# A change to a kernel

A Trainium2 kernel in raw Bass. Each change is traced through the code before it is run; then its result is given, and at the end why.

## The inputs

From the reference program:

~~~python
D_MODEL = 1024
BATCH = 1
SEQ = 256
DEPTH = 2
CHUNK = 64
Q_BLOCK = 128
CONV_DIM = D_MODEL // 2
CONV_WIDTH = 3
HG_HEADS = 4
HG_DK = 128
HG_DV = (D_MODEL // 2) // HG_HEADS
HG_FDIM = HG_HEADS * HG_DK
HG_WIDTH = HG_HEADS * HG_DV
SB_HEADS = 16
SB_HEAD_DIM = D_MODEL // SB_HEADS
SB_WIDTH = SB_HEADS * SB_HEAD_DIM
D_FF = 4 * D_MODEL
N_EVEN = (DEPTH + 1) // 2
N_ODD = DEPTH // 2
AB_IN = 3 * CONV_DIM + 2 * HG_FDIM + 2 * HG_WIDTH
AB_MIX = CONV_DIM + HG_WIDTH
AB_SPLITS = [CONV_DIM, 2 * CONV_DIM, 3 * CONV_DIM,
             3 * CONV_DIM + HG_FDIM, 3 * CONV_DIM + 2 * HG_FDIM,
             3 * CONV_DIM + 2 * HG_FDIM + HG_WIDTH]
EPS = 1e-6
SSM_GROUP = 16
N_GROUPS = D_MODEL // SSM_GROUP
SSM_STATE = 64
N_HEADS = 16
HEAD_DIM = D_MODEL // N_HEADS
ATTN_DIM = N_HEADS * HEAD_DIM
D_FF_2 = 4 * D_MODEL
N_A_LAYERS = DEPTH // 2
N_B_LAYERS = DEPTH - N_A_LAYERS
RMS_EPS = 1e-6
DT_MIN = 1e-3
DT_MAX = 1e-1
_drawn_inputs = setup_inputs
def setup_inputs(seed=0):
    out = dict(first_inputs(seed))
    for name, value in second_inputs(seed + 1).items():
        if name != "x":
            out[name + "_2"] = value
    return out
def setup_inputs(seed=0):
    import zlib
    import numpy as np
    out = dict(_drawn_inputs(seed))
    spreads = {}
    factors = {'norm_mix': 4.422,
     'norm_mlp': 20.273,
     'hg_norm': 64.0,
     'lb_logits': 6.332,
     'q_norm': 200.0,
     'k_norm': 200.0,
     'mix_norm_2': 60.011,
     'ssm_log_dt_2': 27.096,
     'ssm_a_re_2': 64.0,
     'ssm_a_im_2': 24.896,
     'ssm_b_re_2': 36.504,
     'ssm_b_im_2': 34.632,
     'ssm_c_re_2': 35.336,
     'ssm_c_im_2': 35.848,
     'kv_norm_2': 57.532,
     'mlp_norm_2': 31.239,
     'w_qkv': 5.119,
     'w_out_c': 5.06,
     'b_f_2': 7.678}
    for name, (base, spread) in spreads.items():
        noise = np.random.default_rng([zlib.crc32(name.encode()), seed]).standard_normal(out[name].shape)
        drawn = base * np.exp(spread * noise) if base else spread * noise
        out[name] = __import__('jax').numpy.asarray(drawn.astype(out[name].dtype))
    for name, factor in factors.items():
        out[name] = (out[name] * factor).astype(out[name].dtype)
    return out
~~~

## The kernel

This version passes the check below. Parts that the changes do not touch are left out, as marked.

~~~python
from contextlib import ExitStack
import numpy as np
import concourse.bass as bass
from concourse import mybir
F32 = mybir.dt.float32
F32R = mybir.dt.float32r
I32 = mybir.dt.int32
ALU = mybir.AluOpType
ACT = mybir.ActivationFunctionType
AX = mybir.AxisListType
P = 128
D = 1024
S = 256
KT = D // P
FF = 4 * D
CW = 2 * P
NB = S // P
EPS = 1e-6
UNITS = 6 * D // P
START_GROUPS = 4
ADA_COLS = 7 * 512 + P
MLP_CHUNKS = FF // CW
HG_HEADS = 4
HEADS = 16
HD = D // HEADS
ARENA = 24576
GROUPS = 64
GC = 16
# ... lines 29 to 31 left out
W = P + S
# ... lines 33 to 40 left out
Q_IN, Q_V0, Q_OUT0, Q_MLP0 = 0, 12, 14, 18
Q_QK, Q_V1, Q_OUT1, Q_MLP1 = 50, 58, 62, 66
# ... lines 43 to 46 left out
MLP_AT = (Q_MLP0, Q_MLP1, Q_MLP2, Q_MLP3)
# ... lines 48 to 51 left out
    def mark(self, *key):
        self.n += 1
        self.table[(self.name,) + key] = self.n
        return self.sem, 1
    def at(self, *key):
        return self.sem, self.table.get((self.name,) + key, 1)
    def last(self):
        return self.sem, self.n
# ... lines 60 to 65 left out
def write(nc, p, out, table):
    ctx = ExitStack()
    with ctx:
        pe, vec, act, pool, sp = nc.tensor, nc.vector, nc.scalar, nc.gpsimd, nc.sync
# ... lines 70 to 87 left out
        ident = sb("ident", [P, P])
        ones = sb("ones", [P, P])
        ones_h = sb("ones_h", [P, P])
        blk = sb("ones_blk", [P, P])
        eps16 = sb("eps_16th", [P, 1])
        eps = sb("eps", [P, 1])
# ... lines 94 to 96 left out
        rstd = sb("rstd", [P, S])
        gain = sb("gain", [P, KT])
        small = sb("small", [P, 64])
        arena = sb("arena", [P, ARENA])
# ... lines 101 to 103 left out
        ah = sb("mlp_hi", [P, 2 * S], F32R)
        al = sb("mlp_lo", [P, 2 * S], F32R)
        ptile = sb("params", [P, sum(w for _, w in PARAM_COLS)])
        PS = ctx.enter_context(nc.psum_tensor("PS", [P, 4096], F32))
        act_y = act_a
        par = {}
# ... lines 110 to 113 left out
        def bank(b, n=512):
            return PS[:, b * 512:b * 512 + n]
# ... lines 116 to 128 left out
        pool_step = signal("gpsimd_step")
        w_lo = signal("w_lo_ready")
        vec_mod = signal("modulation_ready")
        vec_norm = signal("vector_norm_step")
        vec_out = signal("vector_evacuated")
        vec_mlp = signal("vector_mlp_step")
        vec_mix = signal("vector_mixer_step")
        w_hi = signal("w_hi_ready")
        act_norm = signal("scalar_norm_step")
        ada_row = signal("ada_rows_copied")
        act_out = signal("scalar_evacuated")
        act_mlp = signal("scalar_mlp_step")
        act_mix = signal("scalar_mixer_step")
        w_used = signal("w_used")
# ... lines 143 to 146 left out
        pe_mix = signal("tensor_mixer_step")
# ... lines 148 to 151 left out
        u1, vt1, work1 = carve(16 * S, NB * D, ARENA - 16 * S - NB * D)
        qk1 = u1.rearrange("p (m t) -> p m t", m=16)
        vt1 = vt1.rearrange("p (b n) -> p b n", b=NB)
# ... lines 155 to 159 left out
        masks = [arena[:, ARENA - 1024 + n * P:ARENA - 1024 + (n + 1) * P] for n in range(8)]
# ... lines 161 to 205 left out
            pool.tensor_copy(masks[7], ident[:]).then_inc(*pool_step.mark("masks"))
# ... lines 207 to 225 left out
        def pe_group(g, row_bank=7):
            if g >= START_GROUPS + 1:
                pe.wait_ge(*ada_row.at(g - 1))
            for kh in range(2):
                t, here, n = ada_slot(g, kh)
                t = t.rearrange("p (a k n) -> p a k n", a=4, k=4)
                pe.wait_ge(here, 16 * n)
                for k in range(4):
                    for a in range(4):
                        m = pe.matmul(PS[32 * a:32 * a + 32, row_bank * 512:row_bank * 512 + P],
                                      cpad[:, 4 * kh + k, :], t[:, a, k, :], start=kh == 0 and k == 0,
                                      stop=kh == 1 and k == 3, skip_group_check=True, tile_position=(0, 32 * a))
                m.then_inc(*ada_read.mark(2 * (g - START_GROUPS) + kh))
        def act_rows(g, row_bank=7):
            act.wait_ge(*ada_read.at(2 * (g - START_GROUPS) + 1))
            if g >= 4:
                act.wait_ge(*ada_col.at(g - 4))
            act.activation(ada_rows[:, g % 4, :], bank(row_bank, P), ACT.Copy).then_inc(*ada_row.mark(g))
        def pe_columns(g, at=ADA_COLS):
            pe.wait_ge(*ada_row.at(g))
            pe.matmul(PS[:, at + 4 * g:at + 4 * g + 4], ada_rows[:, g % 4, :], ident[:, 0:97:32],
                      start=True, stop=True, skip_group_check=True).then_inc(*ada_col.mark(g))
        def vec_mod_add(a0, a1, at=ADA_COLS):
            vec.wait_ge(*ada_col.at(a1 // 4 - 1))
            vec.tensor_tensor(mod[:, a0:a1], PS[:, at + a0:at + a1], par["ada_b"][:, a0:a1],
                              ALU.add).then_inc(*vec_mod.mark(a1))
            vec.wait_ge(*vec_mod.last())
# ... lines 253 to 271 left out
        def pe_up(q, o_of, token_major=False, wide=False, first=None, apart=False, norm=None, free=False):
# ... lines 273 to 314 left out
        def half_bank(q, b=0):
            return lambda t: PS[:, (b + q % 2) * 512 + t * S:(b + q % 2) * 512 + (t + 1) * S]
        def pe_gemm(q0, n, evacuated, token_major=False, first=None, norm=None, after=None, free=False,
                    banks=None):
            for i in range(n):
# ... lines 320 to 322 left out
                pe_up(q, (banks or half_bank)(q), token_major, first=first if i == 0 else None,
                      norm=norm if i == 0 else None, free=free and i == n - 1)
                if after is not None and i in after:
                    after[i]()
        def act_copies(q0, n, dst, token_major=False, scale=None, before_last=None):
# ... lines 328 to 341 left out
        def vec_scaled(q0, n, dst, scale=None, before=None, after=None, b=0):
            for i in range(n):
# ... lines 344 to 347 left out
                vec.wait_ge(*w_used.at(q))
                o, z = dst[:, 2 * i:2 * i + 2, :], bank(b + q % 2).rearrange("p (a t) -> p a t", a=2)
                if scale is None:
                    m = vec.tensor_tensor(o, z, rstd2, ALU.mult)
                else:
                    m = vec.scalar_tensor_tensor(o, z, scale, rstd2, ALU.mult, ALU.mult)
# ... lines 354 to 363 stand in the diff
                for t in range(2):
                    tile = 2 * i + t
                    c = gate[:, tile:tile + 1] if gate is not None else one[:]
                    vec.scalar_tensor_tensor(x[:, tile, :], bank(q % 2)[:, t * S:(t + 1) * S], c,
                                             x[:, tile, :], ALU.mult, ALU.add).then_inc(
# ... lines 369 to 378 stand in the diff
            for k in range(KT):
                act_tile_hi(j, k, g, q0 + n - 1)
            for k in range(KT - per, KT):
                act_tile_square(j, k)
# ... lines 383 to 419 left out
        def split_of(j):
            return lambda k: act_norm.at(j, "hi", k), lambda k: vec_norm.at(j, "lo", k)
# ... lines 422 to 472 left out
        def pe_mlp(l, j, groups=None, between=None):
# ... lines 474 to 485 left out
            def down(q, c):
# ... lines 487 to 503 left out
                for i, (w, a) in enumerate(((wh, ah), (wh, al), (wl, ah))):
                    pe.wait_ge(*(act_mlp.at(l, c, "hi"), vec_mlp.at(l, c, "lo"), w_lo.at(q, 0))[i])
                    for kk in range(2):
# ... lines 507 to 510 left out
                        for n in range(KT):
                            m = pe.matmul(PS[:, n * S:(n + 1) * S], w[:, kk, n * P:(n + 1) * P],
                                          a[:, kk * S:(kk + 1) * S],
                                          start=c == 0 and kk == 0 and n % 2 == 0 and i == 0, stop=False,
                                          skip_group_check=True)
                m.then_inc(*w_used.mark(q))
            if l < 2:
                pe.wait_ge(*vec_norm.at(j, "shift lo"))
            up(q0, 0)
            for c in range(MLP_CHUNKS):
# ... lines 521 to 531 stand in the diff
            q0 = MLP_AT[l]
            def square(c):
                act.wait_ge(*vec_mlp.at(l, c, "evacuated"))
                if l < 2:
# ... lines 536 to 539 left out
                    act.wait_ge(*act_mlp.last())
# ... lines 541 to 549 left out
            for c in range(MLP_CHUNKS - 1):
# ... lines 551 to 553 left out
                if between is not None:
                    act_prep(q + 2)
                    square(c + 1)
# ... lines 557 to 564 stand in the diff
            split(MLP_CHUNKS - 1, q - 1)
            if q + 1 < TOTAL:
                act_prep(q + 1)
        def vec_mlp_program(l, j, between=None):
            q0 = MLP_AT[l]
            a2 = act_a[:].rearrange("p (a t) -> p a t", a=2)
            def evacuate(q, c):
                vec.wait_ge(*w_used.at(q))
# ... lines 573 to 602 left out
        def vec_mlp_end(l, j, gate, g=None):
# ... lines 604 to 737 left out
            def settle():
                vec.wait_ge(*vec_mix.last())
# ... lines 740 to 758 left out
        def vec_mixer0():
            lb, oml = small[:, 16:20], small[:, 20:24]
            def settle():
                vec.wait_ge(*vec_mix.last())
# ... lines 763 to 849 left out
            vec.wait_ge(*act_mix.at("hgrn root"))
            vec.reciprocal(kl[:, 0:S], kl[:, 0:S]).then_inc(*vec_mix.mark("hgrn rstd"))
            for h in range(HG_HEADS):
                vec.wait_ge(*pe_mix.at("hgrn spread", h))
                vec.tensor_tensor(heads(y_)[:, h, :], heads(y_)[:, h, :], hgrn_spread(h), ALU.mult).then_inc(
                    *vec_mix.mark("hgrn y", 4 + h))
            for m in range(4, 8):
# ... lines 857 to 877 stand in the diff
                act_prep(q + 1)
# ... lines 879 to 884 stand in the diff
                        act_wait_free(q, k)
                        act.activation(hh[:, k, :], xn[:, k, :], ACT.Identity, bias=shift[:, k:k + 1]).then_inc(
                            *act_norm.mark(2, "hi in full", k))
                if i < 8:
                    act.wait_ge(*vec_out.at(q))
# ... lines 890 to 905 stand in the diff
                        vec.scalar_tensor_tensor(hl[:, k, :], xn[:, k, :], shift[:, k:k + 1],
                                                 hh[:, k, :].bitcast(F32), ALU.add, ALU.subtract).then_inc(
                            *vec_norm.mark(2, "lo in full", k))
                if i < 8:
                    vec.wait_ge(*w_used.at(q))
                    b = qkv_bank(i, 0) + S
# ... lines 912 to 921 stand in the diff
            pe.matmul(o, vt[:, 0, h * HD:(h + 1) * HD], w_s0, start=True, stop=False, skip_group_check=True)
# ... lines 923 to 929 stand in the diff
            vec.wait_ge(*act_mix.at(name, "hi", pr))
# ... lines 931 to 1065 stand in the diff
            return t.rearrange("p (g c) -> p g c", g=GROUPS)
        def gic(t):
            return t.rearrange("p (g i c) -> p g i c", g=GROUPS, i=TAPS)
        to_out, toep, to_state = [arena[:, n * 8192:(n + 1) * 8192] for n in range(3)]
# ... lines 1070 to 1075 left out
        prod = adaf[:, 3072:4096]
        taps = prod
# ... lines 1078 to 1084 stand in the diff
        def act_ssm_steps():
            act.wait_ge(ssm_here, 48)
            act.activation(dt, ldt, ACT.Exp).then_inc(*act_mix.mark("ssm dt"))
        def act_ssm_rotations():
# ... lines 1089 to 1094 left out
        def vec_ssm_angles():
# ... lines 1096 to 1111 left out
            for part in (PI_A, PI_B, PI_C):
                vec.wait_ge(*vec_mix.last())
                vec.scalar_tensor_tensor(th, rn, -part, th, ALU.mult, ALU.add).then_inc(*vec_mix.mark())
            vec.wait_ge(*vec_mix.last())
# ... lines 1116 to 1118 left out
        def pool_settle():
            pool.wait_ge(*pool_step.last())
        def pool_inputs_to_states():
# ... lines 1122 to 1128 stand in the diff
            pool.memset(powr[0], 1.0)
            pool.memset(powi[0], 0.0).then_inc(*pool_step.mark())
# ... lines 1131 to 1156 left out
        TABLE_STEPS = 56
        def vec_table(n):
# ... lines 1159 to 1190 left out
            elif part == 0:
                vec.tensor_tensor(gic(to_out)[:, :, i, :], gc(cs), wide(powr[i + 1]), ALU.mult).then_inc(
                    *vec_mix.mark("table", n))
            elif part == 1:
                o = gic(to_out)[:, :, 7, :] if i < 7 else gc(csw)
                vec.tensor_tensor(o, gc(csw), wide(powi[i + 1]), ALU.mult).then_inc(*vec_mix.mark("table", n))
            else:
                o = gic(to_out)[:, :, 7, :] if i < 7 else gc(csw)
# ... lines 1199 to 1209 stand in the diff
                for n in range(8 * (c - 8), 8 * (c - 7)):
                    if n % 4 == 0 and c == 9:
                        pe.wait_ge(*act_mix.at("ssm taps", n // 4 - 2))
                    for a in range(4):
                        g = 4 * n + a
                        o = (6 + n // 4 % 2) * 512 + n % 4 * P
                        m = pe.matmul(PS[32 * a:32 * a + 32, o:o + P], xa_flat[:, g * GC:g * GC + 32],
                                      to_state[:, g * P:(g + 1) * P], start=True, stop=True, skip_group_check=True,
                                      tile_position=(0, 32 * a))
# ... lines 1219 to 1226 left out
            if 10 <= c <= 13:
                for n in range(4 * (c - 10), 4 * (c - 9)):
# ... lines 1229 to 1231 left out
                    else:
                        pe.wait_ge(*act_mix.at("ssm turned", n - 2))
                    for g in range(4):
                        m = pe.transpose(PS[:, b * 512 + g * P:b * 512 + (g + 1) * P],
# ... lines 1236 to 1241 stand in the diff
                    if c == 9:
                        act.wait_ge(*pe_mix.at("ssm taps", b - 2))
                    act.activation(tap_rows[:, b % 2 * 512:b % 2 * 512 + 512], bank(6 + b % 2), ACT.Copy).then_inc(
                        *act_mix.mark("ssm tap rows", b))
# ... lines 1246 to 1255 left out
        def pool_ssm_toeplitz():
# ... lines 1257 to 1261 left out
            for i in range(TAPS - 1):
                rows = (i + 1) * GC
# ... lines 1264 to 1406 left out
            def settle():
                vec.wait_ge(*vec_mix.last())
# ... lines 1409 to 1493 left out
        later, st = work2[:, 5 * W:5 * W + P], work2[:, 5 * W + P:5 * W + P + 32]
# ... lines 1495 to 1532 left out
            def settle():
                vec.wait_ge(*vec_mix.last())
# ... lines 1535 to 1562 left out
            def scores(h):
                po, pr = HD * (h % 2), h // 2
                if h >= 2:
                    pe.wait_ge(*act_mix.at("fox exp", h - 2))
                z = bank(h % 2)
                for c, w, b in ((0, P, 0), (P, S, 1)):
                    zb = z[:, c:c + w]
                    pe.matmul(zb, qk2[po:po + HD, pr, b * P:(b + 1) * P], qk2[po:po + HD, 8 + pr, 0:w],
                              start=True, stop=False, skip_group_check=True)
                    pe.matmul(zb, f_parts[po:po + 48, b * P:(b + 1) * P],
                              f_sel[po:po + 48, h:h + 1].to_broadcast([48, w]),
                              start=False, stop=False, skip_group_check=True)
                    pe.matmul(zb, f_sel[po:po + 48, 16 + h:17 + h].to_broadcast([48, P]), f_parts[po:po + 48, 0:w],
                              start=False, stop=False, skip_group_check=True)
                    m = pe.matmul(z[:, c + w - P:c + w], ident[:], later, start=False, stop=True,
                                  skip_group_check=True)
                m.then_inc(*pe_mix.mark("fox scores", h))
            def turned(h):
                wb = bank(2 + h % 2)
                pe.wait_ge(*vec_mix.at("fox scaled", h))
                if h >= 2:
                    pe.wait_ge(*act_mix.at("fox turned", h - 2))
                for c in (0, P, S):
                    m = pe.transpose(wb[:, c:c + P], we[h % 3][:, c:c + P], ident[:])
                m.then_inc(*pe_mix.mark("fox turned", h))
            def values(h):
                if h % 2 == 0 and h >= 4:
                    pe.wait_ge(*vec_mix.at("fox", "lo", h // 2 - 2))
                pe.wait_ge(*act_mix.at("fox turned", h))
                pe_attend_out("fox", h, fwt[h % 2][:, 0:S], fwt[h % 2][:, S:W], vt2)
# ... lines 1593 to 1685 left out
        gate1b, gate2b = mod[:, UNITS + 16:UNITS + 24], mod[:, UNITS + 40:UNITS + 48]
        SHIFTS = {1: mod[:, 24:32], 2: mod[:, UNITS:UNITS + 8], 3: mod[:, UNITS + 24:UNITS + 32]}
        NORMS = {1: gain, 2: gain, 3: gain,
# ... lines 1689 to 1696 left out
                w_here[q % 2], 16)
# ... lines 1698 to 1705 stand in the diff
                    sync_weights(g // 2)
# ... lines 1707 to 1719 left out
        def scalar_program():
# ... lines 1721 to 1735 left out
            act_mixer0()
# ... lines 1737 to 1752 stand in the diff
            act_ssm()
            act_glu()
            act_mlp_program(2, 5)
# ... lines 1756 to 1775 left out
        def vector_program():
# ... lines 1777 to 1792 left out
            vec_mod_add(16, 40)
            vec_gain(1, par["norm_mlp"][:, 0:KT], mod[:, 32:40])
# ... lines 1795 to 1809 stand in the diff
            vec_full(4, NORMS[4])
            vec_ssm()
            vec_glu(5, NORMS[5])
# ... lines 1813 to 1825 left out
        def tensor_program():
# ... lines 1827 to 1829 left out
            for g in range(START_GROUPS):
                pe_group(g, 2 + g)
                if g:
                    pe_columns(g - 1)
            pe_columns(START_GROUPS - 1)
# ... lines 1835 to 1844 stand in the diff
            pe_ssm()
            pe_gemm(Q_GLU, 8, vec_out.at, free=True, banks=lambda q: half_bank(q, 6),
                    first=(lambda k: act_mix.at("ssm hi", k), lambda k: vec_mix.at("ssm lo", k)))
# ... lines 1848 to 1892 left out
    both = lambda v: np.tile(v, 2)[:, None]
# ... lines 1894 to 1921 left out
~~~

## The check

Each version is built for the chip and then run in the instruction-level simulator with its race detector on. The run must end, and the outputs must be finite and agree with the reference within bounds. A version can fail by a data race, a semaphore race, a deadlock, NaN or inf, wrong values, a read of memory that it has not written, or a refusal by the build. The simulator fills memory that was never written with NaN and refuses most reads of bytes that still belong to an earlier tile.

## Change 1, to the kernel above

~~~diff
--- before.py
+++ after.py
@@ -354,10 +354,12 @@
                 m.then_inc(*vec_out.mark(q))
                 if after is not None and i in after:
                     after[i]()
-        def vec_residual(q0, j, gate, g):
+        def vec_residual(q0, j, gate, g, between=None):
             for i in range(4):
                 q = q0 + i
                 vec_prep(q + 1)
+                if between is not None and i in between:
+                    between[i]()
                 vec.wait_ge(*w_used.at(q))
                 if i == 3:
                     vec_tile_lo(j, 0, g)
@@ -369,10 +371,12 @@
                         *vec_norm.mark(j, "x", tile))
             for k in range(1, KT):
                 vec_tile_lo(j, k, g)
-        def act_residual(q0, j, g, n=4):
+        def act_residual(q0, j, g, n=4, between=None):
             per = KT // n
             for i in range(n):
                 act_prep(q0 + i + 1)
+                if between is not None and i in between:
+                    between[i]()
                 if i:
                     for k in range(per * (i - 1), per * i):
                         act_tile_square(j, k)
@@ -521,11 +525,10 @@
                 if c + 1 < MLP_CHUNKS:
                     up(q0 + 2 * c + 1, c + 1)
                 down(q0 + 2 * c + 2 if c + 1 < MLP_CHUNKS else q0 + 2 * c + 1, c)
-                if groups is not None and 1 <= c <= 14:
-                    if c % 2:
-                        pe_group(groups + c // 2)
-                    else:
-                        pe_columns(groups + c // 2 - 1)
+                if groups is not None and c - 1 in groups:
+                    pe_columns(groups[c - 1])
+                if groups is not None and c in groups:
+                    pe_group(groups[c])
                 if between is not None:
                     between(c)
         def act_mlp_program(l, j, groups=None, between=None):
@@ -557,8 +560,8 @@
                 else:
                     square(c + 1)
                     act_prep(q + 2)
-                if groups is not None and c % 2 and c <= 13:
-                    act_rows(groups + c // 2)
+                if groups is not None and c in groups:
+                    act_rows(groups[c])
                 if between is not None:
                     between(c)
             q = q0 + 2 * MLP_CHUNKS - 1
@@ -857,21 +860,61 @@
                 vec.wait_ge(*act_mix.at("hgrn hi", m))
                 vec.tensor_tensor(hl[:, m, :], heads(y_)[:, m - 4, :], hh[:, m, :].bitcast(F32),
                                   ALU.subtract).then_inc(*vec_mix.mark("hgrn lo", m))
+        MLP0_GROUPS = {1: 10, 3: 11, 5: 12, 7: 13, 9: 14, 11: 15, 12: 16, 13: 17}
+        QKV_GROUPS = {9: 18, 10: 19}
+        STICK_GROUPS = {0: 20, 2: 21, 4: 22, 6: 23}
         def qkv_bank(i, t):
             return (4 + 2 * (i % 2) + t) * 512
         def qkv_view(i):
+            if i >= 8:
+                return bank(4 + i % 2).rearrange("p (a n) -> p a n", a=2)
             return PS[:, 2048 + i % 2 * 1024:2048 + (i % 2 + 1) * 1024].rearrange("p (a n) -> p a n", a=2)[:, :, 0:S]
+        STRIPS_AT = {2: 0, 4: 1, 6: 2, 8: 3}
+        ROOT_AT = {3: 0, 5: 1, 7: 2, 9: 3}
+        RSTD_AT = {4: 0, 8: 1, 9: 2, 10: 3}
+        SPREAD_AT = {5: 0, 8: 1, 9: 2, 10: 3}
+        NORMED_AT = {6: 0, 9: 1, 10: 2, 11: 3}
+        def pair_of(n):
+            return qk1[:, 2 * n:2 * n + 2, :].rearrange("p m t -> p (m t)")
+        def head_sums(n):
+            return PS[:, 1024 + n * S:1024 + (n + 1) * S]
+        def pe_head_strips(n):
+            for a in range(4):
+                pe.wait_ge(*act_mix.at("stick squares", 2 * n + a // 2))
+                m = pe.matmul(head_sums(n)[32 * a:32 * a + 32, :], blk[:, 0:P:4],
+                              head_sq[n % 2][:, a * S:(a + 1) * S], start=True, stop=True, skip_group_check=True,
+                              tile_position=(0, 32 * a))
+            m.then_inc(*pe_mix.mark("stick sums", n))
+        def pe_head_spread(n):
+            pe.wait_ge(*vec_mix.at("stick rstd", n))
+            if n:
+                pe.wait_ge(*vec_mix.at("stick qk normed", n - 1))
+            for a in (0, 2, 1, 3):
+                m = pe.matmul(PS[:, a * S:(a + 1) * S], half_heads[32 * a:32 * a + 32, :],
+                              head_rs[n][32 * a:32 * a + 32, :], start=True, stop=True, skip_group_check=True,
+                              tile_position=(32 * a, 0))
+            m.then_inc(*pe_mix.mark("stick spread", n))
         def pe_qkv():
             pe.wait_ge(*vec_norm.at(2, "shift lo"))
             for i in range(12):
                 q = Q_QK + i
                 if i >= 2:
                     pe.wait_ge(*act_out.at(q - 2))
-                width = S + 2 if i < 8 else S
-                pe_up(q, lambda t: PS[:, qkv_bank(i, t):qkv_bank(i, t) + width], i >= 8, i < 8,
-                      {0: split_of(2), 8: (lambda k: act_norm.at(2, "hi in full", k),
-                                           lambda k: vec_norm.at(2, "lo in full", k))}.get(i),
-                      True, 2 if i == 0 else None, i == 7)
+                if i < 8:
+                    pe_up(q, lambda t: PS[:, qkv_bank(i, t):qkv_bank(i, t) + S + 2], wide=True,
+                          first=None if i else split_of(2), apart=True, norm=None if i else 2, free=i == 7)
+                else:
+                    pe_up(q, half_bank(q, 4), True,
+                          first=(lambda k: act_norm.at(2, "hi in full", k),
+                                 lambda k: vec_norm.at(2, "lo in full", k)) if i == 8 else None)
+                if i in STRIPS_AT:
+                    pe_head_strips(STRIPS_AT[i])
+                if i in SPREAD_AT:
+                    pe_head_spread(SPREAD_AT[i])
+                if i - 1 in QKV_GROUPS:
+                    pe_columns(QKV_GROUPS[i - 1])
+                if i in QKV_GROUPS:
+                    pe_group(QKV_GROUPS[i])
         def act_qkv(shift):
             for i in range(12):
                 q = Q_QK + i
@@ -879,6 +922,16 @@
                 if i == 0:
                     act_part(2)
                     act_root(2)
+                if i == 1:
+                    act.wait_ge(*w_used.at(Q_QK - 1))
+                    act.wait_ge(*pool_step.at("stick mask"))
+                    act.activation(ah[:, 0:P], ident[:], ACT.Copy)
+                    act.activation(ah[:, P:S], mask_f, ACT.Copy).then_inc(*act_mix.mark("stick mask"))
+                if i in ROOT_AT:
+                    n = ROOT_AT[i]
+                    act.wait_ge(*pe_mix.at("stick sums", n))
+                    act.activation(head_rs[n], head_sums(n), ACT.Sqrt, bias=eps[:]).then_inc(
+                        *act_mix.mark("stick root", n))
                 if i == 7:
                     for k in range(KT):
                         act.wait_ge(*vec_norm.at(2, "normed", k))
@@ -890,16 +943,36 @@
                     for t in range(2):
                         o = qk1[:, 2 * i + t, :]
                         m = act.activation(o, o, ACT.Identity, bias=shift_out(i)[:, t:t + 1])
+                    m.then_inc(*act_out.mark(q))
+                    if i >= 4:
+                        act.wait_ge(*pe_mix.at("stick sums", i // 2 - 2))
+                    act.wait_ge(*act_out.at(q))
+                    act.activation(head_sq[i // 2 % 2][:, i % 2 * 512:i % 2 * 512 + 512], pair_of(i),
+                                   ACT.Square).then_inc(*act_mix.mark("stick squares", i))
                 else:
                     act.wait_ge(*w_used.at(q))
-                    m = act.activation(vt1[:, :, (i - 8) * CW:(i - 7) * CW], qkv_view(i), ACT.Copy)
-                m.then_inc(*act_out.mark(q))
+                    act.activation(vt1[:, :, (i - 8) * CW:(i - 7) * CW], qkv_view(i), ACT.Copy).then_inc(
+                        *act_out.mark(q))
+                if i in QKV_GROUPS:
+                    act_rows(QKV_GROUPS[i])
         def vec_qkv(g, shift):
+            def settle():
+                vec.wait_ge(*vec_mix.last())
             for i in range(12):
                 q = Q_QK + i
                 vec_prep(q + 1)
                 if i == 0:
                     vec_rstd(2)
+                if i == 2:
+                    front, back = small[:, 50:51], small[:, 51:52]
+                    vec.tensor_reduce(front, ident[:].rearrange("p (n a c) -> p n a c", n=4, a=2)[:, :, 0, :], AX.XY,
+                                      ALU.add).then_inc(*vec_mix.mark())
+                    settle()
+                    vec.tensor_scalar(back, front, -1.0, 1.0, ALU.mult, ALU.add).then_inc(*vec_mix.mark())
+                    settle()
+                    for c, ind in ((0, front), (64, back)):
+                        vec.tensor_scalar(half_heads[:, c:c + 64], ones[:, 0:64], ind, float(D // 16), ALU.mult,
+                                          ALU.mult).then_inc(*vec_mix.mark())
                 if i == 7:
                     for k in range(KT):
                         vec.wait_ge(*act_norm.at(2, "hi in full", k))
@@ -912,10 +985,41 @@
                     vec.tensor_copy(shift_out(i), PS[:, b:b + 513:512])
                     vec.tensor_tensor(qk1[:, 2 * i:2 * i + 2, :], qkv_view(i), rstd2, ALU.mult).then_inc(
                         *vec_out.mark(q))
+                if i in NORMED_AT:
+                    n = NORMED_AT[i]
+                    vec.wait_ge(*pe_mix.at("stick spread", n))
+                    for j in range(2):
+                        two = pair_of(2 * n + j)
+                        vec.scalar_tensor_tensor(two, two, par["q_norm"] if n < 2 else par["k_norm"], bank(j),
+                                                 ALU.mult, ALU.mult).then_inc(*vec_mix.mark("stick qk normed", n))
+                if i in RSTD_AT:
+                    n = RSTD_AT[i]
+                    vec.wait_ge(*act_mix.at("stick root", n))
+                    vec.reciprocal(head_rs[n], head_rs[n]).then_inc(*vec_mix.mark("stick rstd", n))
                 if i in (3, 4, 5, 6):
                     for k in (2 * i - 6, 2 * i - 5):
                         vec.scalar_tensor_tensor(xn[:, k, :], x[:, k, :], g[:, k:k + 1], rstd[:], ALU.mult,
                                                  ALU.mult).then_inc(*vec_norm.mark(2, "normed", k))
+        WA, WB = 6144, 16384
+        bt = [arena[:, WA + n * W:WA + (n + 1) * W] for n in range(4)]
+        om = [arena[:, WA + (4 + n) * W:WA + (5 + n) * W] for n in range(4)]
+        late = arena[:, WA + 8 * W:WA + 9 * W]
+        mask_f, half_heads = [arena[:, WA + 9 * W + n * P:WA + 9 * W + (n + 1) * P] for n in range(2)]
+        prs = [arena[:, WB + n * (W + 2):WB + (n + 1) * (W + 2)] for n in range(2)]
+        swt = [arena[:, WB + 800 + n * W:WB + 800 + (n + 1) * W] for n in range(4)]
+        head_rs = [arena[:, WB + 2400 + n * S:WB + 2400 + (n + 1) * S] for n in range(4)]
+        head_sq = [arena[:, 22528 + n * 1024:23552 + n * 1024] for n in range(2)]
+        def pe_pair_out(name, pr, wt, vt):
+            for b in range(NB):
+                for n in range(2):
+                    h = 2 * pr + n
+                    if b == 0:
+                        pe.wait_ge(*act_mix.at(name + " turned", h))
+                    o = PS[HD * n:HD * n + HD, (6 + pr % 2) * 512 + b * P:(6 + pr % 2) * 512 + S]
+                    w = wt[h % 4]
+                    m = pe.matmul(o, vt[:, b, h * HD:(h + 1) * HD], w[:, S:W] if b else w[:, 0:S], start=b == 0,
+                                  stop=b == 1, skip_group_check=True, tile_position=(0, HD * n))
+            m.then_inc(*pe_mix.mark(name, "out", pr))
         def pe_attend_out(name, h, w_s0, w_s1, vt):
             po, pr = HD * (h % 2), h // 2
             o = PS[po:po + HD, (6 + pr % 2) * 512:(6 + pr % 2) * 512 + S]
@@ -923,7 +1027,7 @@
             pe.matmul(o[:, P:S], vt[:, 1, h * HD:(h + 1) * HD], w_s1, start=False, stop=True,
                       skip_group_check=True).then_inc(*pe_mix.mark(name, "out", h))
         def act_pair_hi(name, pr):
-            act.wait_ge(*pe_mix.at(name, "out", 2 * pr + 1))
+            act.wait_ge(*pe_mix.at(name, "out", pr if name == "stick" else 2 * pr + 1))
             src = PS[:, (6 + pr % 2) * 512:(6 + pr % 2) * 512 + S]
             act.activation(hh[:, pr, :], src, ACT.Copy).then_inc(*act_mix.mark(name, "hi", pr))
         def vec_pair_lo(name, pr):
@@ -931,135 +1035,100 @@
             src = PS[:, (6 + pr % 2) * 512:(6 + pr % 2) * 512 + S]
             vec.tensor_tensor(hl[:, pr, :], src, hh[:, pr, :].bitcast(F32), ALU.subtract).then_inc(
                 *vec_mix.mark(name, "lo", pr))
-        bt = [work1[:, n * W:(n + 1) * W] for n in (0, 1, 2)]
-        om = [work1[:, n * W:(n + 1) * W] for n in (3, 4)]
-        ST0 = 5 * W
-        prs = [work1[:, ST0 + n * (W + 2):ST0 + (n + 1) * (W + 2)] for n in (0, 1)]
-        ST1 = ST0 + 2 * (W + 2)
-        swt = [work1[:, ST1 + n * W:ST1 + (n + 1) * W] for n in (0, 1)]
-        late, keep = rstd, work1[:, ST1 + 2 * W:ST1 + 3 * W]
-        sq2 = [work1[:, 0:512], work1[:, 512:1024]]
-        rs2 = [work1[:, 1024:1536], work1[:, 1536:2048]]
-        def pair_of(n):
-            return qk1[:, 2 * n:2 * n + 2, :].rearrange("p m t -> p (m t)")
         def pool_stick():
-            pool.wait_ge(*vec_mix.at("stick masks begun"))
-            pool.affine_select(out=late[:, P:S], in_=late[:, P:S], compare_op=ALU.is_ge, fill=0.0,
-                               base=0, pattern=[[1, P]], channel_multiplier=-1)
-            for c in (0, S):
-                m = pool.affine_select(out=keep[:, c:c + P], in_=keep[:, c:c + P], compare_op=ALU.is_ge,
-                                       fill=0.0, base=-1, pattern=[[1, P]], channel_multiplier=-1)
-            m.then_inc(*pool_step.mark("stick masks"))
+            pool.wait_ge(*vec_norm.at(2, "x", 0))
+            pool.memset(mask_f, -1e30).then_inc(*pool_step.mark())
+            pool.wait_ge(*pool_step.last())
+            pool.affine_select(out=mask_f, in_=mask_f, compare_op=ALU.is_ge, fill=0.0, base=0, pattern=[[1, P]],
+                               channel_multiplier=-1).then_inc(*pool_step.mark("stick mask"))
+        def diagonal(z):
+            return z.rearrange("p (a b) -> p a b", b=S)[:, :, 0:P]
         def pe_stick(side):
-            for n in range(8):
-                pe.wait_ge(*act_mix.at("stick squares", n))
-                if n >= 2:
-                    pe.wait_ge(*act_mix.at("stick root", n - 2))
-                pe.matmul(bank(2 + n % 2), blk[:], sq2[n % 2], start=True, stop=True).then_inc(
-                    *pe_mix.mark("stick sums", n))
-            pe.wait_ge(*vec_mix.at("stick qk normed", 7))
-            def scores(h):
-                n, po, pr = h % 2, HD * (h % 2), h // 2
-                if h >= 2:
-                    pe.wait_ge(*act_mix.at("stick om", h - 2))
-                else:
-                    pe.wait_ge(*act_mix.at("stick root", 7))
-                z = bank(n)
-                pe.matmul(z[:, 0:P], qk1[po:po + HD, pr, 0:P], qk1[po:po + HD, 8 + pr, 0:P], start=True,
-                          stop=True, skip_group_check=True)
-                pe.matmul(z[:, P:W], qk1[po:po + HD, pr, P:S], qk1[po:po + HD, 8 + pr, :], start=True,
-                          stop=True, skip_group_check=True).then_inc(*pe_mix.mark("stick scores", h))
-            def turned(h):
-                wb = bank(2 + h % 2)
-                pe.wait_ge(*vec_mix.at("stick weights", h))
-                if h >= 2:
-                    pe.wait_ge(*vec_mix.at("stick turned", h - 2))
-                for c in (0, P, S):
-                    m = pe.transpose(wb[:, c:c + P], bt[h % 3][:, c:c + P], ident[:])
-                m.then_inc(*pe_mix.mark("stick turned", h))
-            def values(h):
-                if h % 2 == 0 and h >= 4:
-                    pe.wait_ge(*vec_mix.at("stick", "lo", h // 2 - 2))
-                pe.wait_ge(*vec_mix.at("stick turned", h))
-                pe_attend_out("stick", h, swt[h % 2][:, 0:S], swt[h % 2][:, S:W], vt1)
-            for step in range(HEADS + 3):
-                if step < HEADS:
+            lower, later = ah[:, 0:P], ah[:, P:S].unsqueeze(1).to_broadcast([P, 2, P])
+            def scores(pr):
+                if pr == 0:
+                    pe.wait_ge(*vec_mix.at("stick qk normed", 3))
+                    pe.wait_ge(*act_mix.at("stick mask"))
+                for c, w, b in ((0, P, 0), (P, S, 1)):
+                    for n in range(2):
+                        if pr and c == 0:
+                            pe.wait_ge(*act_mix.at("stick om", 2 * pr - 2 + n))
+                        rows = slice(HD * n, HD * n + HD)
+                        pe.matmul(bank(n)[:, c:c + w], qk1[rows, pr, b * P:(b + 1) * P], qk1[rows, 8 + pr, 0:w],
+                                  start=c == 0, stop=False, skip_group_check=True)
+                for n in range(2):
+                    pe.matmul(diagonal(bank(n)), lower, later, start=False, stop=True,
+                              skip_group_check=True).then_inc(*pe_mix.mark("stick scores", 2 * pr + n))
+            def turned(pr):
+                for n in range(2):
+                    h = 2 * pr + n
+                    pe.wait_ge(*vec_mix.at("stick weights", h))
+                    if pr:
+                        pe.wait_ge(*act_mix.at("stick turned", h - 2))
+                    for c in (0, P, S):
+                        m = pe.transpose(bank(2 + n)[:, c:c + P], bt[h % 4][:, c:c + P], ident[:])
+                    m.then_inc(*pe_mix.mark("stick turned", h))
+            def values(pr):
+                if pr >= 2:
+                    pe.wait_ge(*vec_mix.at("stick", "lo", pr - 2))
+                pe_pair_out("stick", pr, swt, vt1)
+            for step in range(KT + 2):
+                if step < KT:
                     scores(step)
                 if step in side:
                     side[step]()
-                if 2 <= step <= HEADS + 1:
-                    turned(step - 2)
-                if step >= 3:
-                    values(step - 3)
+                if 1 <= step <= KT:
+                    turned(step - 1)
+                if step >= 2:
+                    values(step - 2)
         def act_stick(side):
-            act.wait_ge(*act_out.last())
-            for n in range(8):
-                if n >= 2:
-                    act.wait_ge(*pe_mix.at("stick sums", n - 2))
-                act.activation(sq2[n % 2], pair_of(n), ACT.Square).then_inc(*act_mix.mark("stick squares", n))
-                act.wait_ge(*pe_mix.at("stick sums", n))
-                if n >= 2:
-                    act.wait_ge(*vec_mix.at("stick qk normed", n - 2))
-                act.activation(rs2[n % 2], bank(2 + n % 2), ACT.Sqrt, bias=eps[:]).then_inc(
-                    *act_mix.mark("stick root", n))
-            act.wait_ge(*vec_mix.at("stick qk normed", 7))
-            for step in range(HEADS + 3):
-                if step < HEADS:
-                    h = step
-                    n = h % 2
-                    act.wait_ge(*pe_mix.at("stick scores", h))
-                    if h >= 3:
-                        act.wait_ge(*pe_mix.at("stick turned", h - 3))
-                    if h >= 2:
-                        act.wait_ge(*vec_mix.at("stick weights", h - 2))
-                    act.activation(bt[h % 3], bank(n)[:, 0:W], ACT.Sigmoid, scale=HD ** -0.5)
-                    act.activation(om[n], bank(n)[:, 0:W], ACT.Sigmoid, scale=-HD ** -0.5).then_inc(
-                        *act_mix.mark("stick om", h))
+            for step in range(KT + 2):
+                if step < KT:
+                    for h in (2 * step, 2 * step + 1):
+                        act.wait_ge(*pe_mix.at("stick scores", h))
+                        if h >= 4:
+                            act.wait_ge(*pe_mix.at("stick turned", h - 4))
+                            act.wait_ge(*vec_mix.at("stick weights", h - 4))
+                        z = bank(h % 2)[:, 0:W]
+                        act.activation(bt[h % 4], z, ACT.Sigmoid, scale=HD ** -0.5)
+                        act.activation(om[h % 4], z, ACT.Sigmoid, scale=-HD ** -0.5).then_inc(
+                            *act_mix.mark("stick om", h))
+                if 1 <= step <= KT:
+                    for h in (2 * step - 2, 2 * step - 1):
+                        act.wait_ge(*pe_mix.at("stick turned", h))
+                        if h >= 4:
+                            act.wait_ge(*pe_mix.at("stick", "out", h // 2 - 2))
+                        act.activation(swt[h % 4], bank(2 + h % 2)[:, 0:W], ACT.Copy).then_inc(
+                            *act_mix.mark("stick turned", h))
                 if step in side:
                     side[step]()
-                if step >= 3 and step % 2 == 0:
-                    act_pair_hi("stick", (step - 4) // 2)
+                if step >= 2:
+                    act_pair_hi("stick", step - 2)
         def vec_stick(side):
-            vec.wait_ge(*act_out.at(Q_OUT1 - 1))
-            vec.memset(late[:, 0:P], 0.0)
-            vec.memset(late[:, P:S], 1.0)
-            vec.memset(keep, 1.0).then_inc(*vec_mix.mark("stick masks begun"))
-            for n in range(8):
-                g = par["q_norm"] if n < 4 else par["k_norm"]
-                vec.wait_ge(*act_mix.at("stick root", n))
-                vec.reciprocal(rs2[n % 2], rs2[n % 2]).then_inc(*vec_mix.mark())
+            def settle():
                 vec.wait_ge(*vec_mix.last())
-                vec.scalar_tensor_tensor(pair_of(n), pair_of(n), g, rs2[n % 2], ALU.mult, ALU.mult).then_inc(
-                    *vec_mix.mark("stick qk normed", n))
-            vec.wait_ge(*vec_mix.last())
+            vec.memset(late, 0.0).then_inc(*vec_mix.mark())
+            settle()
+            vec.memset(late[:, P - 1:P], 1.0)
             for n in (0, 1):
-                vec.memset(prs[n][:, P:P + 1], 1.0)
-                vec.memset(prs[n][:, W + 1:W + 2], 1.0).then_inc(*vec_mix.mark())
-            vec.wait_ge(*pool_step.at("stick masks"))
-            for step in range(HEADS + 3):
-                if step < HEADS:
-                    h, q = step, prs[step % 2]
-                    o = om[step % 2]
-                    vec.wait_ge(*act_mix.at("stick om", h))
-                    vec.tensor_tensor_scan(q[:, 0:P][:, ::-1], o[:, 0:P][:, ::-1], late[:, P:S][:, ::-1], 1.0,
-                                           ALU.mult, ALU.max).then_inc(*vec_mix.mark())
-                    vec.tensor_tensor_scan(q[:, P + 1:W + 1][:, ::-1], o[:, P:W][:, ::-1], late[:, ::-1], 1.0,
-                                           ALU.mult, ALU.max).then_inc(*vec_mix.mark())
-                    vec.wait_ge(*vec_mix.last())
-                    vec.tensor_tensor(bt[h % 3][:, 0:P], bt[h % 3][:, 0:P], q[:, 1:P + 1], ALU.mult)
-                    vec.tensor_tensor(bt[h % 3][:, P:W], bt[h % 3][:, P:W], q[:, P + 2:W + 2],
-                                      ALU.mult).then_inc(*vec_mix.mark("stick weights", h))
+                vec.memset(prs[n][:, W:W + 1], 1.0).then_inc(*vec_mix.mark())
+            settle()
+            for step in range(KT + 2):
+                if step < KT:
+                    for h in (2 * step, 2 * step + 1):
+                        vec.wait_ge(*act_mix.at("stick om", h))
+                        if step:
+                            vec.wait_ge(*vec_mix.at("stick weights", h - 2))
+                        vec.tensor_tensor_scan(prs[h % 2][:, 0:W][:, ::-1], om[h % 4][:, ::-1], late[:, ::-1], 1.0,
+                                               ALU.mult, ALU.max).then_inc(*vec_mix.mark("stick later", h))
+                    for h in (2 * step, 2 * step + 1):
+                        vec.wait_ge(*vec_mix.at("stick later", h))
+                        vec.tensor_tensor(bt[h % 4], bt[h % 4], prs[h % 2][:, 1:W + 1], ALU.mult).then_inc(
+                            *vec_mix.mark("stick weights", h))
                 if step in side:
                     side[step]()
-                if 2 <= step <= HEADS + 1:
-                    h = step - 2
-                    vec.wait_ge(*pe_mix.at("stick turned", h))
-                    if h >= 2:
-                        vec.wait_ge(*pe_mix.at("stick", "out", h - 2))
-                    vec.tensor_tensor(swt[h % 2], bank(2 + h % 2)[:, 0:W], keep, ALU.mult).then_inc(
-                        *vec_mix.mark("stick turned", h))
-                if step >= 3 and step % 2 == 0:
-                    vec_pair_lo("stick", (step - 4) // 2)
+                if step >= 2:
+                    vec_pair_lo("stick", step - 2)
         def wide(t):
             return t.unsqueeze(2).to_broadcast([P, GROUPS, GC])
         def gc(t):
@@ -1078,7 +1147,6 @@
         def act_ssm_load():
             w0 = GROUPS * 3
             act.wait_ge(*vec_mod.at(96))
-            act.wait_ge(*vec_mix.at("stick qk normed", 7))
             act.dma_start(adaf[:, 26 * 64:29 * 64], p["ssm_in"][:, 0:w0]).then_inc(ssm_here, 16)
             act.dma_start(arena[:, 10240:12288], p["ssm_in"][:, w0:w0 + 2048]).then_inc(ssm_here, 16)
             act.dma_start(xa_flat, p["ssm_in"][:, w0 + 2048:w0 + 4096]).then_inc(ssm_here, 16)
@@ -1122,7 +1190,7 @@
             pool.wait_ge(*act_mix.at("ssm rotation"))
             pool.wait_ge(ssm_here, 48)
             pool.wait_ge(*vec_mix.at("stick", "lo", 7))
-            pool.wait_ge(*pe_mix.at("stick", "out", 15))
+            pool.wait_ge(*pe_mix.at("stick", "out", 7))
             lr, li = powr[1], powi[1]
             gtt(lr, er, co, ALU.mult)
             gtt(li, er, si, ALU.mult)
@@ -1199,11 +1267,13 @@
                 vec.tensor_tensor(gic(to_out)[:, :, i, :], gic(to_out)[:, :, i, :], o, ALU.subtract).then_inc(
                     *vec_mix.mark("table", n))
         def vec_ssm_tables(c, place):
-            for n in ((4 * c,) if place == 0 else (4 * c + 1, 4 * c + 2, 4 * c + 3)):
-                if n < TABLE_STEPS:
-                    vec_table(n)
+            if c == 0:
+                return
+            for n in ((4 * c - 4,) if place == 0 else (4 * c - 3, 4 * c - 2, 4 * c - 1)):
+                vec_table(n)
         tap_rows = adaf[:, 2048:3072]
         def pe_ssm_taps(c):
+            c -= 1
             if c == 8:
                 pe.wait_ge(*vec_mix.at("table", 31))
             if c in (8, 9):
@@ -1236,6 +1306,7 @@
                                          to_state[:, (4 * n + g) * P:(4 * n + g + 1) * P], ident[:])
                     m.then_inc(*pe_mix.mark("ssm turned", n))
         def act_ssm_taps(c):
+            c -= 1
             if c in (8, 9):
                 for b in (2 * (c - 8), 2 * (c - 8) + 1):
                     act.wait_ge(*pe_mix.at("ssm tap rows", b))
@@ -1698,8 +1769,8 @@
         def sync_program():
             sp.dma_start(par["c"], p["params"][:, 0:KT]).then_inc(par_here, 16)
             groups = {2: [4], 4: [5], 7: [6], 10: [7], 13: [8], 14: [9]}
-            groups |= {Q_MLP0 + 2 + 4 * n: [10 + n] for n in range(7)}
-            groups |= {Q_OUT1: [17], Q_OUT1 + 1: list(range(18, 24))}
+            groups |= {Q_MLP0 + 2 * c: [g] for c, g in MLP0_GROUPS.items()}
+            groups |= {Q_V1: [18], Q_V1 + 2: [19], Q_OUT1: [20], Q_OUT1 + 1: [21, 22, 23]}
             for g in range(START_GROUPS):
                 sync_group(g)
                 if g % 2:
@@ -1737,16 +1808,15 @@
             act.wait_ge(*vec_norm.at(1, "gain"))
             act_shift_hi(1, SHIFTS[1])
             act_residual(Q_OUT0, 1, NORMS[1])
-            act_mlp_program(0, 1, groups=10)
+            act_mlp_program(0, 1, groups=MLP0_GROUPS)
             act.wait_ge(*vec_norm.at(2, "gain"))
             act_shift_hi(2, SHIFTS[2])
             act_mlp_end(2, NORMS[2])
             act_qkv(SHIFTS[2])
-            side = {2 * n: (lambda n=n: act_rows(17 + n, 4)) for n in range(7)}
-            act_stick(side | {14: act_ssm_load, 16: act_ssm_steps, 18: act_ssm_rotations})
+            act_stick({c: (lambda g=g: act_rows(g, 4)) for c, g in STICK_GROUPS.items()} | {9: act_ssm_load})
             act.wait_ge(*vec_norm.at(3, "gain"))
             act_shift_hi(3, SHIFTS[3])
-            act_residual(Q_OUT1, 3, NORMS[3])
+            act_residual(Q_OUT1, 3, NORMS[3], between={1: act_ssm_steps, 2: act_ssm_rotations})
             act_mlp_program(1, 3, between=act_ssm_taps)
             act.wait_ge(*pool_step.at("toeplitz"))
             act_full(4)
@@ -1795,15 +1865,15 @@
             vec_shift_lo(1, SHIFTS[1])
             vec_residual(Q_OUT0, 1, gate1, NORMS[1])
             vec_mlp_program(0, 1)
-            vec_mod_add(40, 68)
+            vec_mod_add(40, 72)
             vec_gain(2, par["norm_mix"][:, KT:2 * KT], mod[:, UNITS + 8:UNITS + 16])
             vec_shift_lo(2, SHIFTS[2])
             vec_mlp_end(0, 2, gate2, NORMS[2])
             vec_qkv(NORMS[2], SHIFTS[2])
-            vec_stick({13: lambda: vec_mod_add(68, 96, 5 * 512), 17: vec_ssm_angles})
+            vec_stick({2: lambda: vec_mod_add(72, 80), 8: lambda: vec_mod_add(80, 96, 5 * 512)})
             vec_gain(3, par["norm_mlp"][:, KT:2 * KT], mod[:, UNITS + 32:UNITS + 40])
             vec_shift_lo(3, SHIFTS[3])
-            vec_residual(Q_OUT1, 3, gate1b, NORMS[3])
+            vec_residual(Q_OUT1, 3, gate1b, NORMS[3], between={2: vec_ssm_angles})
             vec_mlp_program(1, 3, between=vec_ssm_tables)
             vec.wait_ge(*pool_step.at("toeplitz"))
             vec_mlp_end(1, 4, gate2b)
@@ -1835,10 +1905,10 @@
             pe_mixer0()
             pe_gemm(Q_OUT0, 4, added(1, Q_OUT0),
                     first=(lambda k: act_mix.at("hgrn hi", k), lambda k: vec_mix.at("hgrn lo", k)), free=True)
-            pe_mlp(0, 1, groups=10)
+            pe_mlp(0, 1, groups=MLP0_GROUPS)
             pe_qkv()
-            pe_stick({2 * n + t: (lambda n=n, t=t: pe_columns(17 + n, 5 * 512) if t else pe_group(17 + n, 4))
-                      for n in range(7) for t in range(2)})
+            pe_stick({c: (lambda g=g: pe_group(g, 4)) for c, g in STICK_GROUPS.items()}
+                     | {c + 1: (lambda g=g: pe_columns(g, 5 * 512)) for c, g in STICK_GROUPS.items()})
             pe_gemm(Q_OUT1, 4, added(3, Q_OUT1), first=mixed_of("stick"), free=True)
             pe_mlp(1, 3, between=pe_ssm_taps)
             pe_full(4)
~~~

### Trace

1. Hunks in order.
- `vec_residual`, `act_residual`: gain `between` hooks.
- `pe_mlp`, `act_mlp_program`: groups come from a dict; MLP0 now carries 10..17 (row bank 7, columns at `ADA_COLS`).
- QKV: V chunks move to banks 4/5. Head sums go to banks 2/3, spreads to banks 0/1. New arena buffers are `head_sq`, `head_rs`, `half_heads`, `mask_f`. Groups 18, 19 use bank 7.
- New `pe_pair_out` writes banks 6/7, 256 columns.
- Stick: two heads per step, additive mask through `ah`, one scan, four `bt`/`om`/`swt` slots.
- SSM: load moved to stick step 9, steps and angles into the residual, taps and tables one chunk later.
- Programs: `vec_mod_add` ranges become 40–72, 72–80 and 80–96 (the last at 5*512); groups 20..23 run in stick.

2. MLP0 groups. At c=12 PE runs `pe_columns(15)` then `pe_group(16)`; at c=13 columns 16 then group 17; at c=14 columns 17. Does row bank 7 get overwritten before its copy? `pe.wait_ge(*ada_row.at(g - 1))` stands in `pe_group`, and the scalar copy at c follows `ada_read` of the same group. Keys go to 13, and the scalar loop covers 0..14, so every group gets its rows. Then `vec_mod_add(40, 72)` waits `ada_col` 17, written at c=14.

3. Arena. WA=6144, W=384: `bt` and `om` fill 6144..9216, `late` 9216..9600, `mask_f` 9600..9728, `half_heads` to 9856. `prs` is 16384..17156, `swt` 17184..18720, `head_rs` 18784..19808, `head_sq` 22528..24576. qk1 and vt1 end at 6144, and the SSM load takes 10240..12288. These are disjoint. The old masks at 23552 belong to mixer 0, before this layer.

4. Head chain, first trip. Scalar squares 0 and 1 (i=0,1) feed `pe_head_strips(0)` at PE i=2; the root comes at scalar i=3, the reciprocal at vector i=4, the spread at PE i=5, and the multiply at vector i=6. Last trip: squares 6, 7; strips at PE i=8; root at i=9; rstd at vector i=10; spread at PE i=10; normed at vector i=11. Middle: vector i=9 does normed 1 before rstd 2, while `pe_head_spread(2)` at PE i=9 needs both. No cycle appears.

5. Bank 2: root 0 reads it and strips 1 write its other half. Strips 1 wait for squares 3, which the scalar queue issues after root 0 at i=3; that queue is strict FIFO by the Trainium skill's tensor engine page, so the increment follows the read. Bank 3 has the same pattern with squares 7 after root 2.

6. Spread: `for a in (0, 2, 1, 3)` with `tile_position=(32 * a, 0)` puts row tiles 0 and 1 into bank 0 and row tiles 2 and 3 into bank 1. The PSUM page of the Trainium skill says that different row tiles may not access one bank at the same time and leaves the ordering to software. Only a matmul to the other bank stands between a=0 and a=1, with no wait. This is a possible bank conflict on silicon; whether the simulator models it is not shown.

7. V chunks. q=50+i has the parity of i, so `half_bank(q, 4)` and `bank(4 + i % 2)` agree. Does group 18 at PE i=9 hit bank 7 while chunk 7 is still read there? PE i=9 waits `act_out.at(q - 2)`, which is chunk 7's scalar pass with the shift, after the vector's read. That closes it. Columns 18 and 19 land at 3712+72..3712+80 = 3784..3792, bank 7 offsets 200..208, at PE i=10 and 11. They are still unread when the stick part begins.

8. Mask and scan. `mask_f` is -1e30 where key >= query; `ah` holds ident and that mask, written after `w_used.at(Q_QK - 1)`. `diagonal` picks columns 0:128 and 256:384, which are the two diagonal blocks. Each score bank has one `start` matmul at c=0; the second block finds cleared bits and overwrites. The sigmoids give 0 and 1 on masked entries. The scan state is reset to 1 at P-1 by `late`, and `prs[:, W:W+1]` is set to 1. Column P-1 of `bt` is 0 in the first block, so the cross-block neighbour is harmless. The values agree with the removed `keep` mask.

9. Slots of four: scalar writes of `bt[h % 4]` wait `turned` and `weights` of h-4, and `swt[h % 4]` waits `out` of pair h//2-2. `prs[h % 2]` waits weights h-2. These close.

10. Who reads columns 3784..3792, and when? The vector program has `2: lambda: vec_mod_add(72, 80)` in the stick side, with the default `at=ADA_COLS`. Vector step 2 therefore runs scans 4 and 5, weights 4 and 5, then this PSUM bank 7 read, then `vec_pair_lo("stick", 0)`.

11. Who writes bank 7 in the stick part? `pe_pair_out` with pr=1 writes `(6 + pr % 2) * 512 ..+ S` = 3584..3840 on all 128 partitions, which contains 3784..3792. It runs as `values(1)` at PE step 3.

12. Does a wait order step 10's read before step 11's write? PE step 3 in order:
- `scores(3)` waits scalar `om` 4 and 5.
- `pe_columns(21, 5*512)` waits `ada_row` 21, from the scalar side at step 2. `act_rows` there waits only `ada_read` of 21 and `ada_col` of 17.
- `turned(2)` waits vector weights 4 and 5 and scalar turned 2 and 3. Weights 5 is incremented before the `vec_mod_add`, so it proves nothing about it.
- `values(1)`: `if pr >= 2` skips the vector "lo" wait, and the remaining waits are scalar turned 2 and 3, copied at scalar step 2.

13. Might the scalar path carry the edge indirectly? Scalar step 2 waits vector weights 0 and 1 for om 4 and 5, and PE turned 2 and 3, which need weights 2 and 3. All are older than the read. No wait on `vec_mod` 80 is on the path; the printed waits on `vec_mod` are `act_ssm_load` (96, scalar step 9) and the vector's own. The first wait that would cover the read is PE `values(2)`, on lo 0, one step too late.

14. In practice the vector read comes soon after weights 5, while PE still has six transposes to do, so values would often survive. The accesses are unordered all the same: same bytes, same bank, tensor write against vector read.

15. The rest. `vec_mod_add(80, 96, 5*512)` at step 8 follows columns 23 at PE step 7, and scalar step 9 waits 96, so no cycle. Bank 4's reuse by group 20 is closed by `ada_row` 19, copied after V chunk 10. Tables shift by one and end at n=55 for c=14.

16. Weighing: step 12 is a missing order on every schedule, and step 6 points to the same class. The forecast is a data race between `vec_mod_add(72, 80)` and `pe_pair_out` of pair 1 on PSUM bank 7.

Verdict before the run: it fails with a data race (chance of passing: 10 in 100).

### Result

The version failed with a data race.

~~~text
PsumBankConflict: PSUM bank conflict (core 0): PE WRITE(PS) and the earlier Activation READ(PS) both use PSUM bank 2, partitions 0-31, and nothing orders them: the earlier instruction is Activation instruction #298 and engine PE is only synchronized with Activation instructions through #297.
Prior Instruction I-1329 : ACT Activation wait:S[tensor_mixer_step]>=19 out=[dt.float32@arena_set+18784:[[24576, 128], [1, 256]]] in=[dt.float32@PS_set+1024:[[4096, 128], [1, 256]], dt.float32@eps_set:[[1, 128], [1, 1]], 1, 0] func=ActivationFunctionType.Sqrt  update:S[scalar_mixer_step]++1
Current Instruction I-8940 :  PE Matmult wait:S[scalar_mixer_step]>=24 out=[dt.float32@PS_set+1280:[[4096, 32], [1, 256]]] in=[dt.float32@arena_set+23552:[[24576, 128], [1, 256]], dt.float32@ones_blk_set:[[128, 128], [4, 32]]] start_tensor_calc=True stop_tensor_calc=True tile_size=(128, 32) tile_position=(0, 0) 
~~~

## Why change 1 failed

Another version passed the same check. Against the failing version:

~~~diff
--- before.py
+++ after.py
@@ -879,6 +879,8 @@
         def head_sums(n):
             return PS[:, 1024 + n * S:1024 + (n + 1) * S]
         def pe_head_strips(n):
+            if n:
+                pe.wait_ge(*act_mix.at("stick root", n - 1))
             for a in range(4):
                 pe.wait_ge(*act_mix.at("stick squares", 2 * n + a // 2))
                 m = pe.matmul(head_sums(n)[32 * a:32 * a + 32, :], blk[:, 0:P:4],
@@ -890,10 +892,13 @@
             if n:
                 pe.wait_ge(*vec_mix.at("stick qk normed", n - 1))
             for a in (0, 2, 1, 3):
+                if a == 1:
+                    pe.wait_ge(*pe_mix.at("stick spread", n, 0))
                 m = pe.matmul(PS[:, a * S:(a + 1) * S], half_heads[32 * a:32 * a + 32, :],
                               head_rs[n][32 * a:32 * a + 32, :], start=True, stop=True, skip_group_check=True,
                               tile_position=(32 * a, 0))
-            m.then_inc(*pe_mix.mark("stick spread", n))
+                if a >= 2:
+                    m.then_inc(*pe_mix.mark("stick spread", n, a - 2))
         def pe_qkv():
             pe.wait_ge(*vec_norm.at(2, "shift lo"))
             for i in range(12):
@@ -987,7 +992,7 @@
                         *vec_out.mark(q))
                 if i in NORMED_AT:
                     n = NORMED_AT[i]
-                    vec.wait_ge(*pe_mix.at("stick spread", n))
+                    vec.wait_ge(*pe_mix.at("stick spread", n, 1))
                     for j in range(2):
                         two = pair_of(2 * n + j)
                         vec.scalar_tensor_tensor(two, two, par["q_norm"] if n < 2 else par["k_norm"], bank(j),
@@ -1870,7 +1875,7 @@
             vec_shift_lo(2, SHIFTS[2])
             vec_mlp_end(0, 2, gate2, NORMS[2])
             vec_qkv(NORMS[2], SHIFTS[2])
-            vec_stick({2: lambda: vec_mod_add(72, 80), 8: lambda: vec_mod_add(80, 96, 5 * 512)})
+            vec_stick({0: lambda: vec_mod_add(72, 80), 8: lambda: vec_mod_add(80, 96, 5 * 512)})
             vec_gain(3, par["norm_mlp"][:, KT:2 * KT], mod[:, UNITS + 32:UNITS + 40])
             vec_shift_lo(3, SHIFTS[3])
             vec_residual(Q_OUT1, 3, gate1b, NORMS[3], between={2: vec_ssm_angles})
~~~

The pair is named in full: a PE matmul writing PS at 1280 (`head_sums(1)`, bank 2, partitions 0-31) from `head_sq` at 23552, against the scalar `Sqrt` reading PS at 1024 (`head_sums(0)`) into `head_rs[0]` at 18784.

`tile_position=(0, 0)` is a=0 of `pe_head_strips(1)`. Its wait is `act_mix.at("stick squares", 2 * n + a // 2)`, which is square 2 for a=0 and a=1; only a=2 and a=3 wait for square 3. The scalar queue issues square 2 in trip i=2 and root 0 in trip i=3, so the matmul's wait can be met before the root runs. The printed wait of that PE trip, `act_out.at(q - 2)`, is also trip 2. By the message PE is synchronized only through #297, and the root is #298. The columns are disjoint, but the bank and partitions are shared.

The repair's `pe.wait_ge(*act_mix.at("stick root", n - 1))` makes strips 1 follow root 0. This cures the fault.

The deciding rule, in the message and the Trainium skill's PSUM page alike, is that two engines on one bank and quadrant must be ordered, whatever the columns. By that page an overlap on the chip raises `PSUM_COLLISION` and mostly gives the reader wrong data. How often they would overlap is not run.

The trace in hindsight. The forecast was right, but by a wrong cause: steps 10 to 13 decided it on bank 7, while the reported pair is in bank 2.

Step 5 is false: "Strips 1 wait for squares 3" holds for a=2 and a=3; a=0 and a=1 wait for square 2, before root 0. Its "same pattern with squares 7" likewise overlooks square 6 for strips 3. There the `first` of PE trip 8 also names "hi in full", which the scalar queue issues after root 2, so bank 3 need not share the fault.

Step 13 is false in one detail: the first PE wait that covers the read is that of `turned(3)` on weights 6, which the vector queue issues after the read. It stands in the same PE step as `values(2)` and before it, so it is still too late for `values(1)`.

Step 14 is false: "six transposes". Three of them wait for weights 4 and not for weights 5, so only the three for head 5 must follow weights 5.

The message leaves steps 6 and 12 open. The passing version has neither fault: a wait on `"stick spread", n, 0` separates the row tiles, and `vec_mod_add(72, 80)` runs at step 0, before the weights 2 and 3 that `values(1)` depends on.

To carry over. When a loop of matmuls waits on an index such as `2 * n + a // 2`, evaluate the wait for the first trip as well as the last. Check that the waits ahead of even the first matmul cover every other engine's earlier read of that PSUM bank and quadrant, disjoint columns included.
